# A change to a kernel

A Trainium2 kernel in Tile. Each change is traced through the code before it is run; then its result is given, and at the end why.

## The inputs

From the reference program:

~~~python
D_MODEL = 1024
BATCH = 1
SEQ = 256
DEPTH = 1
CTX_LEN = 256
GRID_W = 64
EPS = 1e-6
ATT_HEADS = 8
ATT_KV_HEADS = 2
ATT_GROUP = ATT_HEADS // ATT_KV_HEADS
HEAD_DIM = 128
ROPE_PAIRS_PER_AXIS = HEAD_DIM // 4
ROPE_THETA = 10000.0
Q_BLOCK = 128
GLA_HEADS = 4
GLA_DK = 64
GLA_DV = 128
GLA_RANK = 16
GLA_TAU = 16.0
GLA_CHUNK = 64
HY_WIDTH = 512
HY_ORDER = 2
HY_BANDS = 16
HY_EMB = 1 + 2 * HY_BANDS
HY_FFN = 64
HY_DECAY_SLOW = -math.log(1e-2) / 1.5
HY_DECAY_FAST = -math.log(1e-2) / 0.3
N_EXPERTS = 16
N_GROUPS = 4
EXPERTS_PER_GROUP = N_EXPERTS // N_GROUPS
TOP_K = 2
D_EXPERT = 512
N_BRANCH = 3
ATT_Q_W = ATT_HEADS * HEAD_DIM
ATT_KV_W = ATT_KV_HEADS * HEAD_DIM
GLA_K_W = GLA_HEADS * GLA_DK
GLA_V_W = GLA_HEADS * GLA_DV
KV_SPLITS = (ATT_KV_W, ATT_KV_W, GLA_K_W, GLA_V_W, 2 * GLA_RANK)
REST_SPLITS = (ATT_Q_W, GLA_K_W, GLA_V_W, 3 * HY_WIDTH, N_BRANCH * D_MODEL)
N_KV_COLS = sum(KV_SPLITS)
N_IN = N_KV_COLS + sum(REST_SPLITS)
DEPTH_2 = 2
PLE_DIM = 256
def setup_inputs(seed=0):
    out = dict(first_inputs(seed))
    for name, value in second_inputs(seed + 1).items():
        if name != "x":
            out[name + "_2"] = value
    return out
def setup_inputs(seed=0):
    import zlib
    import numpy as np
    out = dict(_drawn_inputs(seed))
    spreads = {}
    factors = {'q_norm_g': 8.0,
     'k_norm_g': 8.0,
     'gla_ba': 8.0,
     'gla_norm_g': 5.134,
     'hy_conv_b': 4.454,
     'hy_pos_b1': 8.0,
     'hy_sin_freq': 8.0,
     'hy_pos_b2': 5.719,
     'hy_decay': 2.85,
     'ab_q_norm_2': 8.0,
     'ab_kv_norm_2': 8.0,
     'c_subln_2': 8.0,
     'ffn_conv_b_2': 8.0}
    for name, (base, spread) in spreads.items():
        noise = np.random.default_rng([zlib.crc32(name.encode()), seed]).standard_normal(out[name].shape)
        drawn = base * np.exp(spread * noise) if base else spread * noise
        out[name] = jnp.asarray(drawn.astype(out[name].dtype))
    for name, factor in factors.items():
        out[name] = (out[name] * factor).astype(out[name].dtype)
    return out
~~~

## The kernel

This version passes the check below. Parts that the changes do not touch are left out, as marked.

~~~python
import math
from contextlib import ExitStack
import numpy as np
import concourse.bass as bass
import concourse.tile as tile
from concourse import mybir
F32 = mybir.dt.float32
F32R = mybir.dt.float32r
I32 = mybir.dt.int32
AF = mybir.ActivationFunctionType
OP = mybir.AluOpType
AX = mybir.AxisListType.X
PSUM = bass.MemoryType.PSUM
N = 256
D = 1024
CAP = 64
N_EXP = 16
# ... lines 18 to 20 left out
CGROUPS = {
    "base": "ident ones up ones16 slots tri invf_a invf_b",
    "pick": "pick",
    "gla": "incl_f incl_b suf_f suf_b low ind",
# ... lines 25 to 30 left out
def shape_constants():
# ... lines 32 to 34 left out
    same = (s // 64) == (t // 64)
# ... lines 36 to 42 left out
    one["low"] = s > t
# ... lines 44 to 47 left out
    for k in ("incl_f", "incl_b", "suf_f", "suf_b", "low", "up", "ind"):
        one[k] = one[k] * sixteenth
    one["ones16"] = np.ones((128, 128)) / 16
    one["slots"] = np.tile(np.arange(64)[None, :] / 16 + 1, (128, 1))
# ... lines 52 to 89 left out
    cols, groups, at, n = {}, {}, [], 0
    for g, names in CGROUPS.items():
        start = n
        for k in names.split():
            v = np.asarray(one[k], dtype=f32)
            cols[k] = (g, slice(n - start, n - start + v.shape[1]))
            at.append(v)
            n += v.shape[1]
        groups[g] = slice(start, n)
# ... lines 99 to 101 left out
def pack(w, kt, cols):
    k, m = w.shape
# ... lines 104 to 107 left out
def lay_out(I):
# ... lines 109 to 114 left out
    ak = w_in[:, 0:256].reshape(D, 2, 128)[:, :, eo].reshape(D, 256)
    aq = w_in[:, 1312:2336].reshape(D, 8, 128)[:, :, eo].reshape(D, 1024)
# ... lines 117 to 129 left out
    out["moe_gu"] = np.concatenate([pack(np.concatenate([wg[e], wu[e]], 1), 2, 1024) for e in range(N_EXP)], 0)
    down = np.concatenate([pack(wd[e], 2, 1024) for e in range(N_EXP)], 0)
# ... lines 132 to 141 left out
    out["c_qk"] = pack(cw[:, :2048].reshape(D, 2, 4, 256).transpose(0, 2, 1, 3).reshape(D, 2048), 4, 512)
# ... lines 143 to 163 left out
    out["par"] = np.ascontiguousarray(np.concatenate([par[k] for k, _ in PAR], 1))
# ... lines 165 to 189 left out
def offsets(spec):
    out, n = {}, 0
    for k, w in spec:
        out[k] = slice(n, n + w)
# ... lines 194 to 198 left out
def stream_order():
    o = []
    def add(name, lo, hi, kt, cols, cut="k"):
        for i in range(lo, hi):
            o.append((name, i, kt, cols, cut))
# ... lines 204 to 232 left out
    for e in range(N_EXP):
        add("moe_gu", 4 * e, 4 * e + 4, 2, 1024, None)
        if e > 1 and e % 2 == 0 or e == N_EXP - 1:
# ... lines 236 to 257 left out
            if j in range(1, 9):
                add(f"ffn_down{i}", j - 1, j, 2, 1024)
        add(f"ffn_down{i}", 8, 11, 2, 1024)
        add(f"ple_gate{i}", 0, 4, 4, 512)
    return o
# ... lines 263 to 269 stand in the diff
AHEAD = {None: 3, "last": 5}
MOD2_BRG = {(b, j) for b in range(3) for j in range(4) if (b, j) < (2, 2)}
MOD2_BR = {(b, j) for b in range(2) for j in range(2 if b else 4)}
NEAR = 4
WHOLE = {1, 3}
class Clocked:
# ... lines 276 to 279 left out
    def __getattr__(self, name):
# ... lines 281 to 283 left out
        def call(*args, **kw):
            aps = [x for x in (*args, *kw.values()) if hasattr(x, "tensor") and hasattr(x, "shape")]
            k = self.kind
            n = math.prod(aps[0].shape[1:])
# ... lines 288 to 290 left out
            else:
                if "in_" in kw or len(aps) > 1:
                    n = max(n, math.prod(aps[1].shape[1:]))
# ... lines 294 to 311 left out
    def add(self, gen, beside=None):
        self.jobs.append([gen, max(Clocked.now["S"], Clocked.now["V"]) + 0.15, beside])
        return gen
# ... lines 315 to 333 left out
def program(ctx, tc, A, out, dump=None):
# ... lines 335 to 337 left out
    sb = ctx.enter_context(tc.tile_pool(name="sb", bufs=1))
    pp = ctx.enter_context(tc.tile_pool(name="pp", bufs=8, space=PSUM))
    V, S, G, P = nc.vector, nc.scalar, nc.gpsimd, nc.tensor
    V, S, P = Clocked(V, "V"), Clocked(S, "S"), Clocked(P, "P")
    Clocked.now.update(P=0.0, S=0.0, V=0.0)
    Clocked.there.clear()
    uid = [0]
    def T(shape, name, dt=F32, tag=None):
        n = 4
        for s in shape[1:]:
            n *= s
        if tag is None:
            for t, lim in (("us", 128), ("uh", 512), ("u1", 1024), ("u2", 2048), ("u4", 4096), ("u8", 8192)):
                if n <= lim:
                    tag = t
                    break
        uid[0] += 1
        t = sb.tile(list(shape), dt, tag=tag, bufs=BUFS.get(tag, 1), name=f"{name}{uid[0]}")
        return t
    def T2(shape, name):
        n = 4 * math.prod(shape[1:])
        if n > 4096:
            return T(shape, name + "H", F32R), T(shape, name + "L", F32R)
        t = T([shape[0], 2, *shape[1:]], name, F32R)
        return t[:, 0], t[:, 1]
    def PS(name="ps"):
        uid[0] += 1
        t = pp.tile([128, 512], F32, tag="ps", bufs=8, name=f"{name}{uid[0]}")
        return t
    def mm3(ps, aH, aL, bH, bL, start, stop):
        P.matmul(ps, aH, bH, start=start, stop=False)
        P.matmul(ps, aH, bL, start=False, stop=False)
        P.matmul(ps, aL, bH, start=False, stop=stop)
    def split(h, l, src):
        S.activation(h, src, AF.Copy)
        V.tensor_tensor(l, src, h, op=OP.subtract)
    def bcast(ap, cols):
        return bass.AP(tensor=ap.tensor, offset=ap.offset, ap=[[0, 128], [1, cols]])
    def rsqrt(v, n, tag="us"):
        y = T([128, n], "rs", tag=tag)
        a = T([128, n], "rsa", tag=tag)
        V.tensor_scalar(y.bitcast(I32), v.bitcast(I32), -0.5, 1597463007.0, op0=OP.mult, op1=OP.add)
        for _ in range(3):
# ... lines 381 to 384 left out
    def rsqrt1(v, eps, n=1, between=()):
        w, y, a = (T([128, 1], "rs") for _ in range(3))
# ... lines 387 to 389 left out
        for _ in range(3):
            if between:
                between.pop(0)()
# ... lines 393 to 396 left out
    pieces = [(i, u) for i, o in enumerate(order) for u in range(PIECES.get(o[4], 1))]
    raws, halves = {}, {}
    pos = {"raw": 0, "split": 0, "take": 0}
    def load(depth=None):
        at = order[pieces[min(pos["take"], len(pieces) - 1)][0]]
        at = "last" if at[0][:8] == "ffn_down" and at[1] >= LAST else at[0]
        while pos["raw"] < len(order):
            i = pos["raw"]
            name, b, kt, cols, _ = order[i]
            if len(raws) >= (depth or (RAW_MOE + 2 if at[:3] == name[:3] == "moe" else RAW.get(at, RAW[None]))):
                break
            if len(raws) >= RAW_MOE + 2:
                raws[i] = [T([128, cols], "raw", tag="u4") for _ in range(kt)]
                for k, t in enumerate(raws[i]):
                    nc.sync.dma_start(t, A[name][b][:, k * cols:k * cols + cols])
            else:
                t = T([128, kt, cols], "raw", tag="u8")
                nc.sync.dma_start(t.rearrange("p k c -> p (k c)"), A[name][b])
                raws[i] = t if name[:3] != "moe" else [t[:, k] for k in range(kt)]
            pos["raw"] += 1
# ... lines 417 to 422 left out
    def stream(depth=0):
        load()
        here = pieces[min(pos["take"], len(pieces) - 1)][0]
        depth = depth or ahead_of(*order[here][:2])
        while order[here][0] not in ("mod1", "moe_gu", "moe_down") and pos["split"] < len(pieces) and len(halves) <= depth:
# ... lines 428 to 431 left out
            if cut is not None:
# ... lines 433 to 440 left out
                halves[i, u] = T2(list(w.shape), "w")
                split(*halves[i, u], w)
                if u == n - 1:
                    raws.pop(i)
                    load()
            pos["split"] += 1
    def take(name, b, u=0):
# ... lines 448 to 451 left out
        return halves.pop((i, u)) if order[i][4] is not None else raws.pop(i)
    side = Side()
    def lin_tok(name, first, nk, xs, mts, cols, evac, sub=None, cut=2, hold=0, ready=None):
        ps = {m: PS() for m in mts}
        at, n, kept = 0, nk * cut, []
        def go(m, w, at, last):
            c = sub.get(m, cols) if sub else cols
            kt = w[0].shape[1]
# ... lines 460 to 464 left out
            side.tick()
        for i in range(n):
            if i == 0 and ready:
                ready(mts[0])
            w = take(name, first + i // cut, i % cut)
# ... lines 470 to 473 left out
            at += w[0].shape[1]
# ... lines 475 to 481 left out
    def lin_two(name, xs, evac, ready):
        ps = {(n, m): PS() for n in range(2) for m in range(2)}
        for part in ((0, 1, 2, 3, 4, 5), (6, 7)):
            kept = []
            for m in range(2):
                for j, i in enumerate(part):
# ... lines 488 to 499 left out
    def lin_feat(wh, wl, j, x, ps):
        kt = wh.shape[1]
        c = slice(j * 128, j * 128 + 128)
# ... lines 503 to 505 left out
    def feat_block(name, b, x, per=1):
        for u in range(2):
            wh, wl = take(name, b, u)
            for j in range(per):
# ... lines 510 to 513 left out
                side.tick()
# ... lines 515 to 517 left out
    def load_consts(g, eng):
        sp = CSPAN[g]
        t = T([128, sp.stop - sp.start], "c_" + g, tag={"base": "c_base", "win": "u4"}.get(g))
        eng.dma_start(t, A["cdata"][:, sp])
# ... lines 522 to 527 left out
    def load_x(name):
        xc.append(T([128, 2, D], name))
# ... lines 530 to 532 left out
    fl = {k: T(shape, k, tag=tag) for k, shape, tag in (
# ... lines 534 to 538 left out
    load_consts("pick", G)
    load_consts("base", nc.sync)
    G.memset(fl["decay"], 0.0)
    G.dma_start(fl["decay"][0:128:32], A["decay"].rearrange("o (q c) -> (o q) c", q=4))
    S.dma_start(fl["skip"], A["skip"])
    rows = {}
    def load_row(name, eng=S):
        cols, n = ROWS[name]
        t = T([128, n], name)
        eng.dma_start(t, bcast(A[name], n))
# ... lines 549 to 551 left out
    load(4)
# ... lines 553 to 561 left out
    def sin_of(dst, src, n, parts):
        k = T([parts, n], "sk")
        r = src
        magic = 12582912.0
        V.tensor_scalar(k, src, 1 / (2 * math.pi), magic, op0=OP.mult, op1=OP.add)
        V.tensor_scalar(k, k, magic, None, op0=OP.subtract)
# ... lines 568 to 572 left out
    def hy_filters():
# ... lines 574 to 578 left out
        dH, dL = T2([128, 512], "dr")
        S.activation(dH, drow, AF.Copy)
        for i, w in enumerate((w1, w2)):
# ... lines 582 to 590 left out
            if i == 0:
                V.tensor_tensor(dL, drow, dH, op=OP.subtract)
# ... lines 593 to 598 left out
        ex = [T([128, 2048], "ex") for _ in range(2)]
# ... lines 600 to 604 left out
        for m in range(2):
# ... lines 606 to 611 left out
            if m == 0:
                G.memset(f[0:1, :, 1, :], 0.0)
# ... lines 614 to 616 left out
            V.tensor_tensor(O_[m], f[:, :, 0], f[:, :, 1], op=OP.subtract)
# ... lines 618 to 628 left out
        sp = st["spec"] = [T([128, 2, 2, 512], "spec") for _ in range(2)]
        def spectrum(w, src, base):
            for o in range(2):
                for ft in range(2):
                    ps = PS()
                    for m in range(2):
                        P.matmul(ps, fwd[:, m, base + ft * 128:base + ft * 128 + 128], src[m][:, o], start=m == 0, stop=m == 1)
# ... lines 636 to 641 left out
        ps = PS()
# ... lines 643 to 664 left out
    hyf = side.add(hy_filters())
# ... lines 666 to 671 left out
    def normed(i):
        src, ss = xc[i], T([128, 2], "ss")
        for m in range(2):
            j = T([128, D], "junk")
            S.activation(j, src[:, m], AF.Square, accum_out=ss[:, m:m + 1])
# ... lines 677 to 682 left out
    def turned(i):
        t = T([128, 8, 256], "xnT")
        for k2 in range(4):
# ... lines 686 to 707 left out
        for _ in range(STEPS1[k]):
# ... lines 709 to 725 left out
        for k2 in range(0, 10, 2):
# ... lines 727 to 734 left out
    for k2, _ in enumerate(modulated(0)):
        stream(k2 + 0.5)
        for _ in range(STEPS2[k2]):
# ... lines 738 to 761 left out
    def attention():
# ... lines 763 to 786 left out
        for m in range(2):
            src = aq[:, m].rearrange("p (h d) -> p h d", h=8)
# ... lines 789 to 808 left out
        for m in range(4):
            src = kv[:, m, :256].rearrange("p (h d) -> p h d", h=2)
# ... lines 811 to 825 left out
        banks, probs, pts = {}, {}, {}
# ... lines 827 to 847 left out
        def turn(h):
            pt = pts[h] = T([128, 4, 2, 128], "pT")
            for m in range(2):
                ps = PS()
                e, _ = probs.pop((h, m))
# ... lines 853 to 895 left out
    ps = PS()
# ... lines 897 to 900 left out
    def gla():
# ... lines 902 to 913 left out
        for i2 in (1, 0):
# ... lines 915 to 921 left out
            for i, (ps, t) in enumerate(zs):
                S.activation(t, t, AF.Ln, bias=1.0)
                V.scalar_tensor_tensor(las[:, i2, i], ps, 0.0, t, op0=OP.min, op1=OP.subtract)
# ... lines 925 to 929 left out
        for i in range(2):
            ps = PS()
            P.matmul(ps[:, :256], C("low"), cla[:, i, :256], start=True, stop=i == 1)
# ... lines 933 to 939 left out
            V.tensor_tensor(e, e, cgk[:, i].unsqueeze(1).to_broadcast([128, 2, 256]), op=OP.mult)
        ps = PS()
        for i in range(2):
            for dp in range(4):
                c = (i * 4 + dp) * 2
                P.matmul(ps[:, c:c + 2], la[:, i, dp * 128:dp * 128 + 128], C("ind"), start=True, stop=True)
# ... lines 946 to 949 left out
        for d in range(2):
            Sf = states[d] = T([128, 2, 256], "S")
            ps = PS()
            for p in range(2):
                for i in range(2):
                    c = slice(d * 256 + p * 128, d * 256 + p * 128 + 128)
                    v = slice(p * 256, p * 256 + 256)
# ... lines 957 to 962 left out
        first = [True, True]
        def add_o(h, rows, i, p, lhs, rhs, stop):
            P.matmul(po[h][rows, (2 * i + p) * 128:(2 * i + p) * 128 + 128], lhs, rhs, start=first[h], stop=stop)
            first[h] = False
        def direction(d):
            w = "fb"[d]
            for i in ((0, 1), (1, 0))[d]:
                cols = slice(d * 256, d * 256 + 256)
# ... lines 971 to 990 left out
                def added(r):
                    ps = PS()
                    q = slice(r * 64, r * 64 + 64)
                    for p in range(2):
                        v = slice(p * 256, p * 256 + 256)
# ... lines 996 to 1000 left out
                for p in range(2):
                    for h in range(2):
                        q = slice(h * 64, h * 64 + 64)
                        P.matmul(pa2[h][:, p * 128:p * 128 + 128], kT[q, p], qT[q, p], start=True, stop=True)
                for h in range(2):
                    V.copy_predicated(attb[:, d, h:4:2], mk[:, d].unsqueeze(1).to_broadcast([128, 2, 128]),
                                      pa2[h][:, :256].rearrange("p (h t) -> p h t", h=2))
                adds = added(order[0])
                for n, r in enumerate(order):
# ... lines 1010 to 1017 left out
                    if n == 0:
                        for p in range(2):
                            for h in range(2):
                                add_o(h, slice(0, 128), i, p, attb[:, d, 2 * p + h], gv[:, i, p * 256 + h * 128:p * 256 + h * 128 + 128], False)
                    t = slice(r * 64, r * 64 + 64)
                    for p in range(2):
                        for h in range(2):
                            q = slice(h * 64, h * 64 + 64)
# ... lines 1026 to 1034 left out
        V.tensor_tensor(gog.rearrange("p m (h d) -> p (m h) d", d=128), gog.rearrange("p m (h d) -> p (m h) d", d=128),
                        gain.unsqueeze(1).to_broadcast([128, 8, 128]), op=OP.mult)
        yH, yL = T2([128, 4, 256], "yg")
        st["ygla"] = (yH, yL)
        ys = []
        for h in range(2):
# ... lines 1041 to 1048 left out
            V.tensor_tensor(y, o3, r.unsqueeze(2).to_broadcast([128, 4, 128]), op=OP.mult)
# ... lines 1050 to 1053 left out
        for h2 in range(2):
            ps = PS()
            for a in range(2):
                for i in range(2):
                    P.transpose(ps[:, a * 256 + i * 128:a * 256 + i * 128 + 128], ys[a][:, 2 * i + h2], ident)
            split(yH[:, 2 * h2:2 * h2 + 2], yL[:, 2 * h2:2 * h2 + 2], ps.rearrange("p (a t) -> p a t", a=2))
# ... lines 1060 to 1066 left out
    def hyena_cols():
# ... lines 1068 to 1070 left out
        for b in range(6):
# ... lines 1072 to 1079 left out
            side.tick()
        st["uc"] = uc
    def hyena():
# ... lines 1083 to 1087 left out
        fH, fL = T2([128, 2, 512], "fwd")
        split(fH, fL, C("fwd").rearrange("p (m f) -> p m f", m=2))
        invH, invL = T2([128, 4, 256], "inv")
        split(invH, invL, C("inv").rearrange("p (k t) -> p k t", k=4))
        zH, zL = T2([128, 2, 512], "z")
# ... lines 1093 to 1103 left out
        for o in range(2):
            YH, YL = T2([128, 4, 512], "Y")
            sp = st["spec"][o]
            sC, sD = sp[:, 0], sp[:, 1]
            for ft in range(2):
                pr, pi = PS(), PS()
                for ps, b in ((pr, 0), (pi, 256)):
                    for m in range(2):
                        c = slice(b + ft * 128, b + ft * 128 + 128)
# ... lines 1113 to 1116 left out
                V.tensor_tensor(a, a, b, op=OP.subtract)
# ... lines 1118 to 1126 left out
            if o == 0:
                zH, zL = T2([128, 2, 512], "z")
                for m in range(2):
                    ps = PS()
                    for k in range(4):
                        c = slice(m * 128, m * 128 + 128)
# ... lines 1133 to 1137 left out
            else:
                yH, yL = T2([128, 4, 256], "yh")
                st["yhy"] = (yH, yL)
                for c2 in range(2):
                    ps = PS()
                    for a in range(2):
                        c = slice((2 * c2 + a) * 128, (2 * c2 + a) * 128 + 128)
# ... lines 1145 to 1151 left out
    side.finish(hyf)
    hyj = hyena()
    glj = side.add(glj)
    hyj = side.add(hyj)
    acc2, mod2, spreads = {}, [], []
    def mod_block(i):
# ... lines 1158 to 1169 left out
        if k == 7:
            bm = st["bm"]
            V.tensor_tensor(bm, acc2.pop(hf), bm, op=OP.add)
            spreads.append(mod_spread(st.pop("bm")))
# ... lines 1174 to 1176 left out
    def turned_half(src, k4):
        pt = PS()
        for k in range(4):
            P.transpose(pt[:, k * 128:k * 128 + 128], src[:, (4 * k4 + k) * 128:(4 * k4 + k) * 128 + 128], ident)
# ... lines 1181 to 1186 left out
    def mod_spread(rows):
        rH, rL = T2([128, 512], "mrow")
        split(rH, rL, rows)
        yield
        for a in range(2):
            t = T([128, D], "mod2")
            for n in range(2):
                ps = PS()
                q = slice(32 * (2 * a + n), 32 * (2 * a + n) + 32)
# ... lines 1196 to 1200 left out
        if len(mod2) == 2:
            ts = [turned_half(mod2[1], k4) for k4 in range(2)]
# ... lines 1203 to 1209 left out
    for b, br in ((2, "att"), (1, "gla"), (0, "hy")):
        g = T([128, 8, 256], "gate")
        for j in range(4):
# ... lines 1213 to 1217 left out
            side.tick()
# ... lines 1219 to 1223 left out
        side.finish({"att": att, "gla": glj, "hy": hyj}[br])
        y = st["y" + br]
        ys = y.__getitem__ if br == "att" else by_k(y)
        if br == "hy":
            xt = T([128, 2, D], "x")
            G.dma_start(xt, A["x"].rearrange("(m p) d -> p m d", p=128))
            mH, mL = T2([128, 8, 256], "m")
        per = 2 if br == "att" else 4
        for i in range(8 // per):
            for j, ps in enumerate(feat_block("w_br_" + br, i, ys, per // 2)):
                c = slice(per * i + 2 * j, per * i + 2 * j + 2)
# ... lines 1235 to 1240 left out
            side.tick()
# ... lines 1242 to 1247 left out
    def lin_sq(name, xs, evac, before=(), quarters=(0, 1, 2, 3), whole=None):
        ps = {(m, n): PS() for m in range(2) for n in range(2)}
        kept = []
        def go(m, n, q, w):
            for k in range(2):
                first, last = q == quarters[0] and k == 0, q == quarters[3] and k == 1
                if whole and q in WHOLE:
                    P.matmul(ps[m, n], whole(2 * q + k, m), w[:, k, n * 512:n * 512 + 512], start=first, stop=last)
                else:
                    h, l = xs(2 * q + k, m)
                    mm3(ps[m, n], h, l, w[0][:, k], w[1][:, k], first, last)
            side.tick()
        for i, q in enumerate(quarters):
            if q in before:
                before[q]()
            if i == 2 and "prepare" in st:
                st.pop("prepare")()
# ... lines 1265 to 1280 left out
    load_row("row_r", G)
    posi = T([128, 2], "posi", I32)
    G.dma_start(posi, A["pos"])
    lp = T([128, 256], "lamv")
    G.dma_start(lp, bcast(A["lam"], 256))
    g2n = T([128, D], "g2n")
    G.dma_start(g2n, bcast(A["norm2_g"], D))
    rb = T([128, N_EXP], "rb")
    V.tensor_scalar(rb, Rc("router_b"), 0.5, None, op0=OP.add)
    def spread():
        for _ in spreads[1]:
# ... lines 1292 to 1298 stand in the diff
            turned.extend(turned_half(h2s[0][0], k4) for k4 in range(2))
        c = slice(n * 512, n * 512 + 512)
        if n == 0:
            h2s[m] = T([128, D], "h2"), T([128, 2], "ss2")
        h, ss = h2s[m]
        V.tensor_tensor(x1[:, m, c], ps, gate1[:, c], op=OP.mult)
        V.tensor_tensor(x1[:, m, c], x1[:, m, c], xt[:, m, c], op=OP.add)
        j = T([128, 512], "junk2")
# ... lines 1307 to 1313 stand in the diff
            return
# ... lines 1315 to 1332 stand in the diff
        pa[m][n] = PS("pa")
        P.matmul(pa[m][n], ident, x1[:, m, n * 512:n * 512 + 512], start=True, stop=False)
    psr = PS()
    lin_sq("w_out", xs_of((mH, mL)), ev_out, {3: spread}, whole=lambda k, m: msum[:, k, m * 128:m * 128 + 128])
    engines = [mybir.EngineType.PE, mybir.EngineType.DVE, mybir.EngineType.Activation, mybir.EngineType.SP]
    tc.mark_branch_hint_location("full", "LikelyTaken", engines=engines)
    for k4 in range(2):
        turned.append(turned_half(h2s[1][0], k4))
# ... lines 1341 to 1353 stand in the diff
    def R(shape, name):
        return T(shape, name, tag="us")
    sg = R(E3, "scores")
    for m in range(2):
# ... lines 1358 to 1366 stand in the diff
        n = v.shape[1]
        shape = [128, n, 4, 4]
        a, b = T(shape, "ge"), T(shape, "gt")
        other, own = v.unsqueeze(2).to_broadcast(shape), v.unsqueeze(3).to_broadcast(shape)
        V.tensor_tensor(a, other, own, op=OP.is_gt)
        V.tensor_tensor(b, other, own, op=OP.is_ge)
        V.copy_predicated(a, C("tri").bitcast(I32).rearrange("p (i j) -> p i j", i=4).unsqueeze(1).to_broadcast(shape), b)
        V.tensor_reduce(count, a, axis=AX, op=OP.add)
# ... lines 1375 to 1378 left out
    V.scalar_tensor_tensor(top, cnt, 1.5, s4, op0=OP.is_lt, op1=OP.mult)
    gs, cg2 = R([128, 8], "gs"), R([128, 8], "cg")
    V.tensor_reduce(gs, top, axis=AX, op=OP.add)
    ahead(gs.rearrange("p (m g) -> p m g", g=4), cg2.rearrange("p (m g) -> p m g", g=4))
    V.tensor_scalar(cnt, cnt, 1.5, None, op0=OP.is_lt)
# ... lines 1384 to 1390 stand in the diff
    P.matmul(ps[:, 16:32], C("ones16"), mask[:, 0], start=False, stop=False)
# ... lines 1392 to 1398 stand in the diff
    V.tensor_scalar(most_i, most, 16.0, None, op0=OP.mult)
# ... lines 1400 to 1432 stand in the diff
        for a in range(2):
            for m in range(2):
                P.matmul(ps[a * 64:a * 64 + 64, 256:257], d[:, m, a * 64:a * 64 + 64], kept[:, m, 2 * g + a:2 * g + a + 1], start=m == 0, stop=m == 1)
# ... lines 1436 to 1443 stand in the diff
        g, den = R(E3, "gates"), R([128, 2], "den")
        V.tensor_scalar(g, sg, 0.5, 0.5, op0=OP.mult, op1=OP.add)
        V.tensor_tensor(g, mask, g, op=OP.mult)
        V.tensor_reduce(den, g, axis=AX, op=OP.add)
        V.reciprocal(den, den)
        V.tensor_tensor(g, g, den.unsqueeze(2).to_broadcast(E3), op=OP.mult)
        return g
    full = nc.values_load(most_i[0:1, 0:1], min_val=0, max_val=N)
    with tc.If(full > CAP, label="full"):
        gates = weights()
        fT = [h2s[m] for m in range(2)]
        fw = [T([128, 512], "full") for _ in range(2)]
        gu = {(q, m): PS("full") for q in range(2) for m in range(2)}
        hfs, hts = (lambda t: (t[:, 0], t[:, 1]))(T([128, 2, 512], "full")), [T([128, 512], "full") for _ in range(2)]
        turn = [0]
        for m in range(2):
            for k4 in range(2):
                for k in range(4):
                    P.transpose(gu[k4, m][:, k * 128:k * 128 + 128], h2s[m][:, (4 * k4 + k) * 128:(4 * k4 + k) * 128 + 128], ident)
                S.activation(fT[m][:, 512 * k4:512 * k4 + 512], gu[k4, m], AF.Copy)
        for e in range(N_EXP):
            def fetch(k, i, q):
# ... lines 1466 to 1468 left out
                if k == "down" and b % 2 and e > N_EXP - 3:
                    b, c = 2 * (N_EXP - 2 + q) + 1, e % 2 * 2 + i % 2
# ... lines 1471 to 1494 left out
    next(first)
    next(first)
# ... lines 1497 to 1499 left out
    V.tensor_scalar(kept, kept, keep, None, op0=OP.mult)
    gated, hids, done = {}, {}, {}
    low, high = slice(0, 64), slice(64, 128)
    def load_p(i):
        st["pt"] = pt = T([128, 2, 256], "pt", tag="u4")
        S.dma_start(pt, A[f"p{i}"].rearrange("(k p) t -> p k t", p=128))
    def split_p():
        hl = T2([128, 2, 256], "p")
        split(*hl, st.pop("pt"))
        st["p"] = hl
# ... lines 1510 to 1516 stand in the diff
            t = T([128, 512], "gu")
            S.activation(t, ps, AF.Copy)
            gated[e] = t
    def hidden(e):
        t = gated.pop(e)
        ps = PS()
        for f in range(4):
            P.transpose(ps[:, f * 128:f * 128 + 128], t[:, f * 128:f * 128 + 128], ident)
        p4 = ps.rearrange("p (f w s) -> p f w s", f=4, w=2)
        if e % 2 == 0:
            hids[e // 2] = T([128, 2, 4, 64], "hid")
        hid = hids[e // 2][:, e % 2]
# ... lines 1529 to 1535 stand in the diff
        done[g] = back, []
        for i in range(2):
            if not (last and i):
                ws = [take("moe_down", 4 * g + 2 * a + i) for a in range(2)]
            for k, n in ((k, n) for n in range(2) for k in range(2)) if last and i else ((k, n) for k in range(2) for n in range(2)):
                if last and i and not k:
                    wn = take("moe_down", 4 * g + 1 + 2 * n)
                for a, q in enumerate((low, high)):
                    w = wn[a][:, k * 512:k * 512 + 512] if last and i else ws[a][k][:, n * 512:n * 512 + 512]
                    P.matmul(ps[n][q], hid[:, a, 2 * i + k], w, start=i + k == 0, stop=i + k == 2)
                if i and k:
                    y = T([128, 512], "y")
                    V.scalar_tensor_tensor(y, ps[n], gsl, gate2[:, n * 512:n * 512 + 512], op0=OP.mult, op1=OP.mult)
                    if not last:
                        hl = T2([128, 512], "y")
                        split(*hl, y)
                    done[g][1].append(y if last else hl)
    def combine(g):
        back, ys = done.pop(g)
        for n in range(2):
            for m in range(2):
                b = back[:, m * 128:m * 128 + 128]
                if g == N_EXP // 2 - 1:
# ... lines 1559 to 1565 left out
    for w, n in (("a", 8), ("b", 16)):
# ... lines 1567 to 1573 left out
        V.tensor_scalar(k, k, magic, None, op0=OP.subtract)
# ... lines 1575 to 1588 left out
    V.tensor_tensor(pr, lp[:, :, 0], lp[:, :, 1], op=OP.mult)
    l2 = T([128, 2], "lam2")
    V.tensor_reduce(l2, pr, axis=AX, op=OP.add)
    S.activation(l2, l2, AF.Exp)
    V.scalar_tensor_tensor(lam, l2[:, 1:2], -LAMBDA_INIT, l2[:, 0:1], op0=OP.add, op1=OP.subtract)
# ... lines 1594 to 1613 stand in the diff
    load_row("row_b")
    load_consts("win", S)
    load_p(0)
    hidden(N_EXP - 1)
    down(N_EXP // 2 - 1)
    stream(1)
    combine(N_EXP // 2 - 1)
    x = T([128, 2, D], "x2")
    def sum_x(m):
        for n in range(2):
            c = slice(n * 512, n * 512 + 512)
# ... lines 1625 to 1628 left out
    def feat_tile(hl, src, m, nk):
        c = slice(m * 128, m * 128 + 128)
        for k4 in range(0, nk, 4):
            w = min(4, nk - k4)
            ps = PS()
            for a in range(w):
                P.transpose(ps[:, a * 128:a * 128 + 128], src[:, m, (k4 + a) * 128:(k4 + a) * 128 + 128], ident)
            v = ps[:, :w * 128].rearrange("p (a t) -> p a t", a=w)
            if len(hl) == 2:
                split(hl[0][:, k4:k4 + w, c], hl[1][:, k4:k4 + w, c], v)
            else:
                S.activation(hl[0][:, k4:k4 + w, c], v, AF.Copy)
    def to_feat(src, nk, to=None):
        hl = [to] if to is not None else T2([128, nk, 256], "x")
        for m in range(2):
            feat_tile(hl, src, m, nk)
        return hl
    def rope2(v, w, m, nh):
        c2, s2 = rot[w]
        n = c2.shape[3]
        t = T([128, nh, 2, n], "rp", tag="u1")
        v4 = v.rearrange("p h (t n) -> p h t n", t=2)
        for a in range(2):
            V.tensor_tensor(t[:, :, a], v4[:, :, 1 - a], s2[:, m, a].unsqueeze(1).to_broadcast([128, nh, n]), op=OP.mult)
        V.tensor_tensor(v, v, c2[:, m].rearrange("p t n -> p (t n)").unsqueeze(1).to_broadcast([128, nh, 2 * n]), op=OP.mult)
        V.tensor_tensor(v4, v4, t, op=OP.add)
    def soft(ps, scale, e, nb, sm):
        p2 = ps.rearrange("p (m t) -> p m t", m=2)
        V.tensor_reduce(nb, p2, axis=AX, op=OP.max)
# ... lines 1658 to 1660 left out
    def diagonal(r):
        n = r.shape[1]
# ... lines 1663 to 1667 left out
    def score_pair(get, p, add=None):
        banks = [PS(), PS()]
        for m in range(2):
            c = slice(m * 128, m * 128 + 128)
            for a in range(2):
                ps, qk = banks[a][:, m * 256:m * 256 + 256], get(2 * p + a)
# ... lines 1674 to 1677 left out
        for ps in banks:
            if add:
                add(ps)
        return banks
    def turn_head(t, e, d=None):
        ps = PS()
# ... lines 1684 to 1691 left out
    def pair_attention(get, scale, add, v, y, base, ready=lambda: True):
        probs, pts = {}, {}
        yH, yL = y
        def weigh(p):
            ps, pt = PS(), pts.pop(p)
            for k in range(2):
                for a in range(2):
                    c = slice(p * 128 + a * 64, p * 128 + a * 64 + 64)
                    P.matmul(ps[a * 64:a * 64 + 64, :256], v[:, k, c], pt[:, a, k], start=k == 0, stop=k == 1)
            split(yH[:, base + p], yL[:, base + p], ps[:, :256])
        for p in range(6):
            while p > 1 and not ready():
                yield 0.5
            if 0 < p < 5:
                pts[p - 1] = T([128, 2, 2, 256], "pp")
                for a in range(2):
                    turn_head(pts[p - 1][:, a], *probs.pop(2 * p - 2 + a))
            if p < 4:
                banks = score_pair(get, p, add)
            if p < 4:
                new = []
                for ps in banks:
# ... lines 1714 to 1718 left out
            if p < 4:
                yield
                for a, (e, sm) in enumerate(new):
                    probs[2 * p + a] = e, diagonal(sm)
            yield
    def ple_proj(i, p):
        o = T([128, 2, D], "pq")
        ws = [take(f"ple_proj{i}", 0, k) for k in range(2)]
        for m in range(2):
            for n in range(2):
                ps = PS("pq")
                for k in range(2):
                    h, l = xs_of(p)(k, m)
                    c = slice(n * 512, n * 512 + 512)
# ... lines 1733 to 1735 left out
    def mixer_ab(x, evac):
# ... lines 1737 to 1741 left out
        xf = T2([128, 8, 256], "x")
# ... lines 1743 to 1763 left out
        for m in range(2):
            rope2(lat[:, m, 640:].unsqueeze(1), "b", m, 1)
# ... lines 1766 to 1774 left out
        def attention_a():
            f = T([128, 2, 4, 256], "qkT")
            counts.extend((T([128, 128], "idr", F32R), T2([128, 512], "lnc")))
# ... lines 1778 to 1784 left out
            def get(h):
                q = slice((h % 2) * 64, (h % 2) * 64 + 64)
                return [f[q, n, h // 2] for n in range(2)]
            yield from pair_attention(get, 0.125, add_counts, va, y, 0, lambda: 2 in there)
        y = T2([128, 8, 256], "ab")
# ... lines 1790 to 1797 left out
        ps = {(m, n): PS() for m in range(2) for n in range(2)}
        for u in range(2):
            wh, wl = take("ab_kv", 0, u)
            for m in range(2):
# ... lines 1802 to 1804 left out
                side.tick()
        for m in range(2):
# ... lines 1807 to 1810 left out
            V.tensor_copy(kb[:, m, :, 64:], lat[:, m, 640:].unsqueeze(1).to_broadcast([128, 8, 32]))
            rope2(qb[:, m].rearrange("p (h d) -> p h d", h=8)[:, :, 64:], "b", m, 8)
        def attention_b():
            bT = {}
            def turned(p):
                bT[p] = T([96, 2, 2, 256], "bT", tag="u8")
                for w, t in enumerate((qb.rearrange("p m (h d) -> p m h d", h=8), kb)):
# ... lines 1818 to 1824 left out
            turned(0)
            yield
            for p, _ in enumerate(pair_attention(get, 96 ** -0.5, None, vb.rearrange("p m h d -> p m (h d)"), y, 4)):
                if p % 2 == 0 and p < 6:
                    turned(p // 2 + 1)
                    bT.pop(p // 2 - 1, None)
                yield
        jb = side.add(attention_b())
        ja = side.add(attention_a(), jb)
# ... lines 1834 to 1836 left out
        lin_sq("ab_out", xs_of(y), evac, {0: lambda: side.finish(ja), 2: lambda: side.finish(jb)}, (2, 3, 0, 1))
        dump("abH", y[0])
    def mixer_c(x, evac):
        xf = T2([128, 8, 256], "x")
        xs = xs_of(xf)
        yH, yL = T2([128, 8, 256], "yc")
        there = {}
        def attention(n, src):
            def get(j):
                h, q = j // 2, slice((j % 2) * 64, (j % 2) * 64 + 64)
                return qk[0][q, h], qk[1][q, h], qk[0][q, 2 + h], qk[1][q, 2 + h]
            qk = to_feat(src, 4)
            yield
            nb, sm = (lambda t: (t[:, 0], t[:, 1]))(T([128, 2, 2, 2, 2], "sm"))
            banks = [ps for h in range(2) for ps in score_pair(get, h)]
            es = (lambda t: (t[:, 0], t[:, 1]))(T([128, 2, 2, 2, 256], "pe"))
            for j, ps in enumerate(banks):
# ... lines 1854 to 1858 left out
            for h, e in enumerate(es):
# ... lines 1860 to 1865 left out
            for h, e in enumerate(es):
# ... lines 1867 to 1870 left out
            ps, vc = PS("oc"), there.pop(n)
            for h in range(2):
                for m in range(2):
                    c = slice((2 * m + h) * 128, (2 * m + h) * 128 + 128)
# ... lines 1875 to 1884 left out
            V.tensor_tensor(o, o, r.unsqueeze(2).to_broadcast([128, 4, 128]), op=OP.mult)
# ... lines 1886 to 1890 left out
            k, p2 = slice(2 * n, 2 * n + 2), ps.rearrange("p (a t) -> p a t", a=2)
            S.activation(yH[:, k], p2, AF.Copy, scale=sg)
            V.scalar_tensor_tensor(yL[:, k], p2, sg, yH[:, k], op0=OP.mult, op1=OP.subtract)
# ... lines 1894 to 1896 left out
        for w, n in C_ORDER:
# ... lines 1898 to 1909 left out
            if n > 1:
                side.finish(jobs[n - 2])
            jobs.append(side.add(attention(n, qk), jobs[-1] if jobs else None))
        split_p()
        lin_sq("c_out", xs_of((yH, yL)), evac, {q: lambda q=q: side.finish(jobs[q]) for q in range(4)})
        dump("ycH", yH)
    def layer(x, kind, i, run):
        v = T([128, 2, D], "v")
        halves = (slice(0, 512), slice(512, 1024))
        def prepare():
            st["gb"] = gb = T([128, 2, D], "gb")
            nc.sync.dma_start(gb.rearrange("p a d -> p (a d)"), bcast(A[f"{kind}_gb{i}"], 2 * D))
        def evac(m, n, ps):
# ... lines 1923 to 1933 left out
            def centred(c):
                V.scalar_tensor_tensor(v[:, m, c], v[:, m, c], mv[:, 0:1], gb[:, 0, c], op0=OP.subtract, op1=OP.mult)
# ... lines 1936 to 1939 left out
        def feats(m):
            if not m:
                f.extend(T2([128, 8, 256], "x"))
            feat_tile(f, v, m, 8)
        st["prepare"] = prepare
        st["first"] = lambda: feats(0)
        run(evac)
        if "first" in st:
            st.pop("first")()
        return v, f, feats
    def ffn(i, xf, evac):
        pd = [[PS("pd") for _ in range(2)] for _ in range(2)]
# ... lines 1952 to 1954 left out
        def down(j, m, k, ns=(0, 1)):
# ... lines 1956 to 1959 left out
            c = slice(m * 128, m * 128 + 128)
            for n in ns:
                v = slice(n * 512, n * 512 + 512)
                mm3(pd[m][n], hH[:, k, c], hL[:, k, c], wh[:, 0, v], wl[:, 0, v], j == 0 and k == 0, j == 10 and k == 1)
            if m and 1 in ns:
                ws.pop((j, k))
        for j in range(11):
            if j == 9:
                st.pop("prepare")()
# ... lines 1969 to 1977 left out
            hid[j] = T2([128, 2, 256], "fh")
# ... lines 1979 to 1988 left out
        for n in range(2):
            for j, k in last:
                down(j, 1, k, (n,))
            if n:
                st.pop("first")()
            evac(1, n, pd[1][n])
    for i in range(2):
        x, xf, feats = layer(x, "ln_mix", i, lambda evac: (mixer_c if i else mixer_ab)(x, evac))
        pq = ple_proj(i, st.pop("p"))
# ... lines 1998 to 2000 left out
        def evac(m, n, ps):
            c = slice(n * 512, n * 512 + 512)
# ... lines 2003 to 2014 left out
def build(nc, arrays, dump_outs=None):
    A = {k: nc.dram_tensor("in_" + k, a.shape, mybir.dt.from_np(a.dtype), kind="ExternalInput").ap() for k, a in arrays.items()}
    out = nc.dram_tensor("out_0_dram", (1, N, D), F32, kind="ExternalOutput").ap()
# ... lines 2018 to 2027 left out
~~~

## The check

Each version is built for the chip and then run in the instruction-level simulator with its race detector on. The run must end, and the outputs must be finite and agree with the reference within bounds. A version can fail by a data race, a semaphore race, a deadlock, NaN or inf, wrong values, a read of memory that it has not written, or a refusal by the build. The simulator fills memory that was never written with NaN and refuses most reads of bytes that still belong to an earlier tile. Tile gives a tile its slot at its first write; tiles of one tag take their slots in the order in which the code first writes them, while other ready work may be reordered; a deadlock over slots is found when the kernel is built. The race detector takes semaphore waits and drains, with what follows from them, as order. Queue order serves between TensorE's matmuls and transposes, except in the row-tile case below; on another engine it does not order a compute instruction's write after an earlier compute instruction's read, whatever the distance. It also counts as data races, when nothing orders them, two engines on one PSUM bank and 32-partition quadrant, reads included; two matmuls from different row tiles of one tiling mode into one bank and quadrant; and two Pool instructions in which different Q7 cores both read or both write the same 16 partitions, the cores being counted from each operand's start partition. A wait on an engine's compute instruction covers its earlier compute instructions. Most reads of SBUF or PSUM bytes last written under another tensor's name are refused, padding included.

## Change 1, to the kernel above

~~~diff
--- before.py
+++ after.py
@@ -263,7 +263,7 @@
 BUFS = {"u8": 19, "u4": 8, "u2": 6, "u1": 4, "uh": 4, "us": 7}
 LAST = 8
 RAW = {None: 3, "last": 2, "mod1": 8, "moe_gu": 9, "moe_down": 9}
-RAW_MOE = 15
+RAW_MOE = 17
 STEPS2 = (1, 1, 1, 0)
 STEPS1 = (1, 2, 2, 0, 0, 1, 0, 2)
 PIECES = {"k": 2, "c": 2, "3": 3, "": 1}
@@ -1292,7 +1292,7 @@
             pass
         V.scalar_tensor_tensor(mod2[2], mod2[2], 1.0, g2n, op0=OP.add, op1=OP.mult)
     x1 = T([128, 2, D], "x1")
-    h2s, rs, h2, turned = {}, {}, [], []
+    h2s, rs, turned = {}, {}, []
     def ev_out(m, n, ps):
         gate1, shift2, scale2, _ = mod2
         if m and not n:
@@ -1307,7 +1307,7 @@
         S.activation(j, x1[:, m, c], AF.Square, accum_out=ss[:, n:n + 1])
         V.tensor_tensor(h[:, c], x1[:, m, c], scale2[:, c], op=OP.mult)
         if m and n:
-            load(RAW_MOE)
+            load(RAW_MOE - 2)
         if not n:
             if m:
                 normed2(0)
@@ -1315,18 +1315,11 @@
         V.tensor_tensor(ss[:, 0:1], ss[:, 0:1], ss[:, 1:2], op=OP.add)
         rs[m] = rsqrt1(ss[:, 0:1], 1e-6, D)
     def normed2(m, ns=(0, 1)):
-        if not m:
-            h2.extend(T2([128, 2, D], "h2"))
         h = h2s[m][0] if 0 in ns else h2s[m]
         h2s[m] = h
         for n in ns:
             c = slice(n * 512, n * 512 + 512)
             V.scalar_tensor_tensor(h[:, c], h[:, c], rs[m], mod2[1][:, c], op0=OP.mult, op1=OP.add)
-    def high(m):
-        S.activation(h2[0][:, m], h2s[m], AF.Copy)
-    def low(m, n, eng=V):
-        c = slice(n * 512, n * 512 + 512)
-        eng.tensor_tensor(h2[1][:, m, c], h2s[m][:, c], h2[0][:, m, c], op=OP.subtract)
     pa = [{}, {}]
     def residual(i):
         m, n = divmod(i, 2)
@@ -1341,13 +1334,10 @@
         if not k4:
             logits(turned, psr[:, 0:16], True, False)
             residual(0)
-    high(0)
     logits(turned[2:], psr[:, 16:32], False, True)
     normed2(1, (0,))
     for i in range(1, 3):
         residual(i)
-    low(0, 0)
-    h2H, h2L = h2
     gate2 = mod2[3]
     dump("x1", x1)
     E3 = [128, 2, N_EXP]
@@ -1358,9 +1348,6 @@
         V.scalar_tensor_tensor(sg[:, m], psr[:, m * 16:m * 16 + 16], rs[m], st["shifted"], op0=OP.mult, op1=OP.add)
     S.activation(sg, sg, AF.Tanh, scale=0.5)
     normed2(1, (1,))
-    high(1)
-    for n in range(2):
-        low(1, n, G)
     sel = R(E3, "sel")
     V.scalar_tensor_tensor(sel, sg, 0.5, rb.unsqueeze(1).to_broadcast(E3), op0=OP.mult, op1=OP.add)
     def ahead(v, count):
@@ -1384,7 +1371,6 @@
     mask = R(E3, "mask")
     V.scalar_tensor_tensor(mask.rearrange("p m (g e) -> p (m g) e", e=4), cg2.unsqueeze(2).to_broadcast([128, 8, 4]), 0.5, cnt,
                            op0=OP.is_lt, op1=OP.mult)
-    low(0, 1)
     ps = PS()
     mf = mask.rearrange("p m e -> p (m e)")
     P.matmul(ps[:, 0:32], C("up"), mf, start=True, stop=False)
@@ -1392,7 +1378,7 @@
     P.matmul(ps[:, 32:48], C("ones16"), mask[:, 0], start=False, stop=False)
     P.matmul(ps[:, 32:48], C("ones16"), mask[:, 1], start=False, stop=True)
     residual(3)
-    load(RAW_MOE + 2 + 1)
+    load(RAW_MOE + 2 + 2)
     most = R([128, 1], "most")
     V.tensor_reduce(most, ps[:, 32:48], axis=AX, op=OP.max)
     most_i = T([128, 1], "mosti", I32, tag="us")
@@ -1400,33 +1386,27 @@
     rank = R(E3, "rank")
     V.scalar_tensor_tensor(rank.rearrange("p m e -> p (m e)"), ps[:, :32], 1.0, mf, op0=OP.add, op1=OP.mult)
     grouped = {}
-    def gather(q):
-        dp = dps[q] = T([128, 2, 4, 64], "dp", F32R)
-        shape = [128, 2, 4, 64]
-        V.tensor_tensor(dp, rank[:, :, 4 * q:4 * q + 4].unsqueeze(3).to_broadcast(shape),
+    def gather(g):
+        dp = T([128, 2, 2, 64], "dp")
+        shape = [128, 2, 2, 64]
+        V.tensor_tensor(dp, rank[:, :, 2 * g:2 * g + 2].unsqueeze(3).to_broadcast(shape),
                         C("slots").unsqueeze(1).unsqueeze(1).to_broadcast(shape), op=OP.is_equal)
+        d = dp.rearrange("p m a s -> p m (a s)")
         yield
-        xg = xgs[q] = [T([128, 4, 4, 64], "xg") for _ in range(2)]
+        xg = T([128, 8, 2, 64], "xg")
+        grouped[g] = xg,
         for k4 in range(2):
-            banks = [PS(), PS()]
-            for w, src in enumerate((h2H, h2L)):
-                for k2, ps in enumerate(banks):
-                    for m in range(2):
-                        for k in range(2):
-                            c = slice((k4 * 4 + 2 * k2 + k) * 128, (k4 * 4 + 2 * k2 + k) * 128 + 128)
-                            P.matmul(ps[:, k * 256:k * 256 + 256], src[:, m, c], dp[:, m].rearrange("p a s -> p (a s)"),
-                                     start=w + m + k == 0, stop=w + m + k == 3)
-                if w == 0 and q:
-                    yield
-            for k2, ps in enumerate(banks):
-                p4 = ps.rearrange("p (k a s) -> p k a s", k=2, a=4)
-                if k2:
-                    V.tensor_copy(xg[k4][:, 2:4], p4)
-                else:
-                    S.activation(xg[k4][:, 0:2], p4, AF.Copy)
+            ps = PS()
+            for m in range(2):
+                for k in range(4):
+                    c = slice((k4 * 4 + k) * 128, (k4 * 4 + k) * 128 + 128)
+                    P.matmul(ps[:, k * 128:k * 128 + 128], h2s[m][:, c], d[:, m], start=m + k == 0, stop=m + k == 4)
+            p4 = ps.rearrange("p (k a s) -> p k a s", k=4, a=2)
+            if k4:
+                V.tensor_copy(xg[:, 4:], p4)
+            else:
+                S.activation(xg[:, :4], p4, AF.Copy)
             yield
-    def way(g):
-        d = dps[g // 2][:, :, g % 2 * 2:g % 2 * 2 + 2].rearrange("p m a s -> p m (a s)").bitcast(F32)
         ps = PS()
         for m in range(2):
             P.transpose(ps[:, m * 128:m * 128 + 128], d[:, m], ident)
@@ -1436,8 +1416,7 @@
         back, gsl = T([128, 256], "back", F32R), T([128, 1], "gsl")
         S.activation(back, ps[:, :256], AF.Copy)
         V.tensor_copy(gsl, ps[:, 256:257])
-        grouped[g] = (back, gsl)
-    xgs, dps = {}, {}
+        grouped[g] = (xg, back, gsl)
     first = gather(0)
     next(first)
     def weights():
@@ -1510,7 +1489,7 @@
     def gate_up(e, i, ps):
         w = take("moe_gu", 4 * e + i)
         for k in range(2):
-            x = xgs[e // 4][i // 2][:, (2 * i + k) % 4, e % 4]
+            x = grouped[e // 2][0][:, 2 * i + k, e % 2]
             for a, q in enumerate((low, high)):
                 P.matmul(ps[q], x, w[k][:, a * 512:a * 512 + 512], start=i + k == 0, stop=i + k == 4)
         if i == 3:
@@ -1529,7 +1508,7 @@
         S.activation(hid, p4[:, :, 0], AF.Silu)
         V.tensor_tensor(hid, hid, p4[:, :, 1], op=OP.mult)
     def down(g):
-        back, gsl = grouped.pop(g)
+        _, back, gsl = grouped.pop(g)
         hid = hids.pop(g)
         ps = [PS(), PS()]
         last = g == N_EXP // 2 - 1
@@ -1594,20 +1573,21 @@
     V.tensor_scalar(sg, Pc("subln"), 1.0 - LAMBDA_INIT, None, op0=OP.mult)
     for e in range(N_EXP):
         g = e // 2
-        if e % 4 == 1 and e + 3 < N_EXP:
-            nxt = side.add(gather(e // 4 + 1))
+        if e % 2 == 0 and e + 2 < N_EXP:
+            nxt = side.add(gather(g + 1))
         ps = PS()
         for i in range(4):
             gate_up(e, i, ps)
             if i == 1 and e:
                 hidden(e - 1)
-            if i == 0 and e % 2:
-                way(g)
+            if e == 0 and i == 1:
+                for _ in first:
+                    pass
             if i == 2 and e % 2 and g:
                 combine(g - 1)
             if i != 1:
                 side.tick()
-        if e % 4 == 3 and e + 1 < N_EXP:
+        if e % 2 and e + 1 < N_EXP:
             side.finish(nxt)
         if e % 2 == 0 and g:
             down(g - 1)
~~~

### Trace

1. Hunks in order.
 - `RAW_MOE` goes from 15 to 17.
 - The `h2` list is dropped, and `load(RAW_MOE)` becomes `load(RAW_MOE - 2)`.
 - The two 8 KiB F32R halves of h2 (tag u8) go, with `high` and all `low` calls on ACT, DVE and Pool.
 - `load(RAW_MOE + 2 + 1)` becomes `+ 2 + 2`.
 - `gather` works per pair of experts: `dp` [128,2,2,64] F32 (1024 B, u1), one `xg` [128,8,2,64] (4096 B, u4), one bank per `k4`. `way` is folded in at its end.
 - `gate_up` and `down` index `grouped`.
 - The loop adds a gather on even e, drains `first` at e=0 i=1, and finishes `nxt` on odd e.

2. u8 slots (19). The first load gives 17-2=15, the same number as before. The second gives 21. Tiles switch to u4 at `len(raws) >= RAW_MOE + 2` = 19, so 19 raws take u8 and two raws take u4. Formerly it was 17 raws plus h2H and h2L, also 19. `x1` is last read by `residual(3)`, printed just before the second load, so its slot frees without any raw being consumed. No MoE tile printed in the loop has more than 4096 B. The sum is 19 of 19.

3. u4 slots (8). Each u4 raw has kt=2 tiles of 4096 B, so two raws cost four slots where one raw cost two. Also live: `gate2`, and now `h2s[0]` and `h2s[1]` up to the last gather. That is 7. `shift2`, `scale2` and `gate1` are last used by `normed2(1,(1,))` or earlier. Inside the If, `hfs` from `T([128, 2, 512], "full")` is 4096 B, the eighth, and it dies with the branch. Then xg0 is the eighth. Whether a further u4 tile stays alive from left-out lines cannot be seen.

4. Can xg1 deadlock? It is the ninth. Which raws are in u4? The order is gu e0..e2 (0-11), then group 0's four downs, which `take("moe_down", 4*g + 2*a + i)` names (12-15), then e3 (16-19), e4 (20...). So the u4 raws are 19 and 20, freed at e=3 and e=4. xg1 therefore waits for xg0, whose last readers are the e=1 matmuls. Those need raws 4-7 (u8, already loaded) and a bank. PSUM: four `pa`, the two stuck gather banks, gate1 and hidden(0) make 8, with gate0 freed by its copy to `gu` (u2). Nothing e=1 needs comes from xg1, so xg0 is released and xg1 proceeds.

5. Middle trip e=2 and 3, where `down(0)` also writes two u4 tiles: `T2([128, 512], "y")` has n=2048, hence one [128,2,512] tile of 4096 B each. Live: gate2, two h2s, four raw, xg1 = 8. Waiting: xg2, y0, y1. Releases come from e=3 i=3: raw 19 gives two slots, xg1 gives one, exactly three. Does `gate_up(3, 3)` depend on them? In code it follows `combine(0)` at i=2, which needs y0. It writes the gate3 bank, not `pa`, and reads raw 19 and xg1, so its own data do not wait for the blocked combine. Down's own banks are emptied into `y` (u2) before the split, so bank gate3 can open: `pa` 4, gather 2, then two more. Likely no cycle forms. At e=4: gate2, h2s 2, raw 20, xg2, xg3, and y's fit once raw 20 goes at i=0.

6. u1 (4 slots): dp(g+1), back(g), back(g-1), back(g+1). `combine(g-1)` at e=2g+1 frees one and depends on no later back. `dp` has left u2, easing that tag. us gains at most one more overlapping `gsl`; if it has to wait, it waits on `down(g)`, whose inputs are hidden states built from xg tiles, not from the waiting gsl. Some of the remaining us residents stand in left-out lines.

7. Gather arithmetic. Bank k4 holds four 128-column blocks, 512 fp32. `start=m + k == 0` is true only at m=0,k=0; it clears the whole bank's written bits, as the Trainium skill's page on PSUM says. Blocks k=1..3 at m=0 then find clear bits and overwrite; at m=1 all four add. `stop` is at m=1,k=3. Both operands are F32: `h2s[m][:, c]` [128,128] and `d[:, m]` [128,128]. The output is feature × (a s). Chunk (k4*4+k) lands in `xg[:, :4]` or `xg[:, 4:]`, so `xg[:, 2*i + k, e % 2]` picks feature chunk 2i+k, 0 to 7, and slots of expert 2g+a. The former H+L sum equals h2s, so values agree.

8. Generator steps. The first `next` makes dp, the two after the If do k4=0 and k4=1, so xg0 is complete before `gate_up(0,0)`. What remains is the way part, which needs `kept` already scaled by `keep`; the scaling is printed before the loop, and the rest runs at e=0 i=1. `grouped[g] = xg,` lets `gate_up` index `[0]` from then on. `grouped[0]` becomes a triple before `down(0)` at e=2. `side.finish(nxt)` on odd e completes pair g+1 before e+1. The last add is e=12 (14+2<16 is false), finished at e=13; `down(7)` finds its triple.

9. Does the If damage h2s? `fT = [h2s[m] ...]` overwrites them with transposed features, and later gathers read these now, where they used to read h2H/h2L. If the branch is taken, the gathered values are finite but wrong. `V.tensor_scalar(kept, kept, keep, ...)` scales kept, and gsl multiplies each y. That `keep` is zero then stands in left-out lines, but the old design already had to cancel the capped route whenever the full one ran, and finite inputs cancel equally.

10. Removed names: `h2H`, `xgs`, `dps` appear in no remaining printed line. `low` and `high` are still defined as slices before `gate_up`. The removed Pool subtracts carried no hand-written waits; Tile's tracked dependencies order PE reads of h2s after `normed2`. Writes into `xg` come from ACT and DVE out of different banks, one bank per reader.

11. Weighing: arithmetic, indices and generator order hold. The riskiest new access is the first write of xg2 with y0 and y1 behind it in a full u4. It is likely closed by `gate_up(e, i, ps)` at e=3, i=3, which reads none of them and frees three slots. A hidden resident u4 tile would make the build find a deadlock, which is the main remaining risk. The expectation is a pass.

Verdict before the run: it passes the check (chance of passing: 69 in 100).

### Result

The version deadlocked.

~~~text
DeadlockException: Deadlock detected!
Tile xg718_5941 (needed by I-5951, InstActivation from kernel.py::307) is waiting for a slot of tag 'u4' of pool 'sb' (bufs=8); all of that tag's slots are held by h2621_4033, h2632_4083, mod2618_4021, raw676_4229, raw677_4230, raw678_4233, raw679_4234, xg695_5832.
Tile ps727_5989 (needed by I-5990, InstMatmult from kernel.py::307) is waiting for a slot of tag 'ps' of pool 'pp' (bufs=8); all of that tag's slots are held by pa654_4164, pa657_4182, pa658_4184, pa671_4219, ps719_5942, ps720_5952, ps722_5959, ps724_5975.
Tile raw737_6030 (needed by I-6031, InstDMACopy from kernel.py::414) is waiting for a slot of tag 'u8' of pool 'sb' (bufs=19); all of that tag's slots are held by raw641_4117, raw642_4119, raw643_4121, raw644_4123, raw645_4125, raw646_4127, raw647_4129, raw648_4131, raw672_4221, raw673_4223, raw674_4225, raw675_4227, raw716_5933, raw721_5953, raw723_5969, raw726_5983, raw730_6000, raw733_6009, raw735_6017.
If the tiles on a line above must be live at the same time, raise bufs= for their tag or give some of them another tag.
  line 2005, in kernel: build(nc, arrays)
  line 1998, in build: with tile.TileContext(nc) as tc, ExitStack() as ctx:
~~~

## Trying a fix

Pool u4 is full: `h2621`, `h2632`, `gate2` (`mod2618`), four raw halves 676 to 679, and pair 0's `xg695`. Pair 1's `xg718` is the ninth. Its ACT copy waits, so `ps719` stays full and the later Silu reading `ps724` does not run; `ps722` waits for the same `xg`. With four `pa` banks and `ps720`, PSUM is full before `ps727`, pair 1's transpose. Expert 1's `gate_up` at i=3 follows that transpose in the code and should release `xg695`, but never runs. The `u8` line follows. The set-off is `load(RAW_MOE + 2 + 2)`, with h2s now resident. Two u4 raws cannot fit. One still gives nine: `gate2`, two h2s, two halves, two `xg`, two `y`. Stopping at 19 raws, all in u8, leaves seven.

~~~diff
--- before.py
+++ after.py
@@ -1379,5 +1379,5 @@
     P.matmul(ps[:, 32:48], C("ones16"), mask[:, 1], start=False, stop=True)
     residual(3)
-    load(RAW_MOE + 2 + 2)
+    load(RAW_MOE + 2)
     most = R([128, 1], "most")
     V.tensor_reduce(most, ps[:, 32:48], axis=AX, op=OP.max)
~~~

No raw enters u4, so both `xg` tiles and both `y` tiles fit with `gate2` and the h2s tiles: seven of eight. The 19 raws fill u8 exactly, as before, and still exceed the old 18. `dp` is read out before `back` is filled, so u1 needs about three tiles. The untested risk is tag `us`, which now holds two `gsl` tiles beside residents from left-out lines, or a hidden u2 or u4 tile. A pass is likelier. Chance of passing: 77 in 100.

The patched version passed the check.

The run confirms that 19 raws, none in u4, pass; the patched version was not run on a chip. This cures the fault for the check and gives up the two raws queued beyond 19. "One still gives nine" adds up tiles that could overlap in code order; a ninth tile may simply wait for a release, so it proves no deadlock. That `us` and u1 suffice is shown by the pass, not by a count, since some of their tiles stand in left-out lines.

## Why change 1 failed

The rule is that a tile's first write may wait for a slot only if what frees that slot can run without it. Tile's slot counts set it, and the build enforces it. That blocked heads were not overtaken is inferred from the message. Before the change the second load queued 18 raws, one of them in u4. With `gate2`, its two halves, and the two `xg` tiles of the first gather, five of eight slots were used at the first trip.

On a chip. The build stops while the instructions are being ordered, so no program exists and nothing reaches a chip.

The trace in hindsight. Step 4 went wrong. It found that xg1 is the ninth u4 tile and counted the banks to eight, as the message does, then closed with "Nothing e=1 needs comes from xg1". It assumed that no further bank is asked for before `gate_up(1, 3)`. The printed `gather` ends with another `ps = PS()`, and `if i != 1: side.tick()` can reach that part at i=2 of expert 1. Writing down the bank order of expert 1 would have shown the ninth request ahead of the last `xg0` read.

Step 5 leaned on ready work being moved ahead of a blocked one; here the readers of xg0 did not get ahead. Its scenario at e=2 and 3, with four raw tiles in u4, does not arise in the patched version. Step 11 consequently named xg2 as the riskiest write, one gather too late. It also made a hidden u4 tile the main remaining risk, while all eight holders in the message are tiles that the trace had already counted. The counts in step 2, 19 raws in u8 and two in u4, agree with the message.

To carry over. When a change deepens a prefetch that spills into another tag's slots, count that tag and the PSUM banks together at each trip, the first included, and list every later bank request coded before the last read that would free the waiting slot. Do not rest the absence of a cycle on a reordering that Tile may make but need not make.
